# A change to a kernel

A Trainium2 kernel in Tile. Each change is traced through the code before it is run; then its result is given, and at the end why.

## The inputs

From the reference program:

~~~python
D_MODEL = 1024
BATCH = 1
SEQ = 1024
DEPTH = 2
GRID_W = 64
CTX_LEN = 256
HEAD_DIM = 64
M_HEADS = 4
M_WIDTH = M_HEADS * HEAD_DIM
NA_HEADS = 8
NA_WIDTH = NA_HEADS * HEAD_DIM
LRU_WIDTH = D_MODEL - M_WIDTH - NA_WIDTH
LRU_BLOCKS = 4
LRU_BLOCK = LRU_WIDTH // LRU_BLOCKS
N_GATES = 4 * M_HEADS
M_COLS = 4 * M_WIDTH + N_GATES
NA_COLS = 3 * NA_WIDTH
LRU_COLS = 2 * LRU_WIDTH
IN_COLS = M_COLS + NA_COLS + LRU_COLS
MLP_HIDDEN = 4 * D_MODEL
CHUNK = 64
WIN_R_MAX = 8
WIN_C = 16
RPB_R = 2 * WIN_R_MAX - 1
RPB_C = 2 * WIN_C - 1
CONV_W = 4
CONV_LEFT = 2
LRU_C = 8.0
ROPE_BASE = 10000.0
EPS = 1e-6
kernel_name = 'hybrid_mlstm_natten_rglru_dit_block'
~~~

The reference program's inputs, by name, type and shape:

~~~text
x: float32 [1, 1024, 1024]
c: float32 [1, 1024]
ctx: float32 [1, 256, 1024]
c_ctx: float32 [1024]
w_mod: float32 [2, 1024, 6144]
b_mod: float32 [2, 6144]
norm1_g: float32 [2, 1024]
norm2_g: float32 [2, 1024]
w_in: float32 [2, 1024, 3088]
mlstm_gate_b: float32 [2, 4, 4]
mlstm_norm_g: float32 [2, 256]
na_q_norm_g: float32 [2, 64]
na_k_norm_g: float32 [2, 64]
na_rpb: float32 [2, 8, 15, 31]
lru_conv_w: float32 [2, 4, 256]
lru_conv_b: float32 [2, 256]
lru_w_a: float32 [2, 2, 4, 64, 64]
lru_b_a: float32 [2, 2, 256]
lru_w_x: float32 [2, 2, 4, 64, 64]
lru_b_x: float32 [2, 2, 256]
lru_lambda: float32 [2, 2, 256]
w_out: float32 [2, 1024, 1024]
w_mlp1: float32 [2, 1024, 4096]
w_mlp2: float32 [2, 4096, 1024]
~~~

## The kernel

This version passes the check below. Parts that the changes do not touch are left out, as marked.

~~~python
import math
from contextlib import ExitStack, nullcontext
from types import SimpleNamespace
import numpy as np
import concourse.bass as bass
import concourse.tile as tile
from concourse import mybir
from concourse._compat import with_exitstack
F32 = mybir.dt.float32
F32R = mybir.dt.float32r
I32 = mybir.dt.int32
BF16 = mybir.dt.bfloat16
AF = mybir.ActivationFunctionType
OP = mybir.AluOpType
AX = mybir.AxisListType
PSUM = bass.MemoryType.PSUM
DRAM = bass.MemoryType.DRAM
P = 128
# ... lines 19 to 21 left out
NCTX = 256
NLAT = 1024
NTOK = NCTX + NLAT
# ... lines 25 to 31 left out
BLKS = [(0, 256, True), (256, 512, False), (768, 512, False)]
def host_consts():
    t = np.arange(NLAT)
    row = (t // 64).astype(np.float32)
# ... lines 36 to 45 left out
    cs = np.stack([np.tile(cos.T, (2, 1)), np.tile(sin.T, (2, 1))], axis=1)
    ident = np.eye(P, dtype=np.float32)
    flip = np.ascontiguousarray(ident[::-1])
# ... lines 49 to 53 left out
    for ct, (q0, k0) in enumerate(((0, 0), (16, 8), (48, 32))):
        for icp in range(16):
            qc = q0 + 15 - icp
            w0 = min(max(qc - 8, 0), 48)
            kc = k0 + np.arange(32)
# ... lines 59 to 76 left out
def backbone_kernel(ctx: ExitStack, tc: tile.TileContext, I, out, dbg=None):
    nc = tc.nc
    dbg = dbg if dbg is not None else {}
    pe, dve, act, pool, sp = nc.tensor, nc.vector, nc.scalar, nc.gpsimd, nc.sync
# ... lines 81 to 87 left out
    def nm(s):
        seq[0] += 1
        return f"{s}_{seq[0]}"
# ... lines 91 to 96 left out
    sm = ctx.enter_context(tc.tile_pool(name="sm", bufs=2))
# ... lines 98 to 102 left out
    def bank(tag):
        if len(tag) > 1:
            turn[tag] = turn.get(tag, -1) + 1
            tag = tag[turn[tag] % len(tag)]
        return ps.tile([P, 512], F32, name=nm("ps" + tag), tag="ps" + tag, bufs=PSB[tag])
    idj = cp.tile([P, 2, P], F32, name="idj")
    sp.dma_start(idj, I["k_idj"])
    ident = idj[:, 0]
    flip = idj[:, 1]
# ... lines 112 to 136 left out
        for _ in range(3):
# ... lines 138 to 149 left out
    def load_w(src, shape, early=False):
# ... lines 151 to 157 left out
        for i, s_ in enumerate(srcs):
# ... lines 159 to 165 left out
    def w_fm(w, l, c0, r0=0, kt=KT, cols=P):
# ... lines 167 to 208 left out
    def mod_step(l, j, rawpool, bufs, ptag, i=None):
# ... lines 210 to 220 left out
        if i == 3:
# ... lines 222 to 225 left out
            tv = t.rearrange("p (i g v) -> p i v g", i=4, g=4)[:, :, 0:2]
# ... lines 227 to 234 left out
            else:
                dve.tensor_reduce(mo, tv, axis=AX.X, op=OP.add)
                dve.tensor_tensor(mo, mo, cols_l[l][:, 13 + j:17 + j].unsqueeze(2).to_broadcast([P, 4, 2]),
# ... lines 238 to 240 left out
    def mod_pairs(l, j0, j1, rawpool, ptag):
        for j in range(j0, j1, 2):
            raws = []
            for i in range(2):
                raw = rawpool.tile([P, KT, P], F32, name=nm("mr"), tag="mr", bufs=2)
                sp.dma_start(raw, I["w_mod"][l, :, (j + i) * P:(j + i + 1) * P].rearrange("(k p) c -> p k c", p=P))
                raws.append(raw)
            yield
            if j % 4 == 0:
                macc[0] = bank(ptag)
# ... lines 251 to 259 left out
            if j % 4 == 2:
                s = raws[0][:, 0:4]
                dve.tensor_copy(s, t.rearrange("p (i c) -> p i c", i=4))
                for i in range(4):
                    pe.transpose(t[:, i * P:(i + 1) * P], s[:, i], ident)
                mo = modt[l][:, j - 2:j + 2]
                dve.tensor_reduce(mo, t.rearrange("p (i g v) -> p i v g", i=4, g=4)[:, :, 0:2], axis=AX.X, op=OP.add)
                dve.tensor_tensor(mo, mo, cols_l[l][:, 14 + j:18 + j].unsqueeze(2).to_broadcast([P, 4, 2]), op=OP.add)
    msum = []
    def mod_step_e(l, j, rawpool, bufs):
# ... lines 270 to 275 left out
        for v in range(nv):
            a = rawpool.tile([P, P], F32, name=nm("ma"), tag="ma", bufs=4)
            s = cact[:, :, v:v + 1]
            dve.tensor_scalar(a, raw[:, 0], s[:, 0], None, op0=OP.mult)
            for k in range(1, KT):
                dve.scalar_tensor_tensor(a, raw[:, k], s[:, k], a, op0=OP.mult, op1=OP.add)
            msum.append(a)
# ... lines 283 to 285 left out
    def mod_sum(l, j, ns):
        t = bank("c")
        with tc.issue_after(lastpe[0]):
            for i in range(4):
                pe.transpose(t[:, i * P:(i + 1) * P], msum[i], ident)
# ... lines 291 to 293 left out
        dve.tensor_tensor(mo, mo, cols_l[l][:, 16 + j:16 + j + ns].unsqueeze(2).to_broadcast([P, ns, nv]), op=OP.add)
    modq = []
    def tick(n=1):
        d = None
        for _ in range(n):
# ... lines 299 to 308 left out
    def mod_scale(l, which, k0=0, k1=KT):
        nv = 1 if l == DEPTH - 1 and which == 1 else 2
        if k0 == 0:
            scl[l, which] = cp.tile([P, KT, nv], F32, name=f"scl{l}{which}")
        g = cols_l[l][:, 64 + 8 * which + k0:64 + 8 * which + k1]
        sc = modt[l][:, 8 + 24 * which + k0:8 + 24 * which + k1, 0:nv]
        dve.scalar_tensor_tensor(scl[l, which][:, k0:k1], sc, 1.0, g.unsqueeze(2).to_broadcast([P, k1 - k0, nv]),
                                 op0=OP.add, op1=OP.mult)
    def xhat_tiles(bi):
        n = BLKS[bi][1]
        xp = [p_ for n_, _, p_ in xbs if n_ == ("B" if bi == 2 else "A")][0]
# ... lines 320 to 322 left out
    def stat_add(acc, bi, xk, k, tp):
        off, n, _ = BLKS[bi]
        if k == 0:
            if not acc:
                acc["all"] = tp.tile([P, NTOK], F32, name=nm("acc"), tag="yr")
# ... lines 328 to 333 left out
    def stat_of(acc, bi):
        nt = BLKS[bi][1] // P
        st = bank("c")
        for i in range(nt):
            pe.transpose(st[:, i * P:(i + 1) * P], acc[bi][:, i * P:(i + 1) * P], ident)
        s = sm.tile([P, nt], F32, name=nm("st"), tag="st")
        dve.tensor_reduce(s, st[:, :nt * P].rearrange("p (i c) -> p i c", i=nt), axis=AX.X, op=OP.add)
        return s
    def norm_block(l, which, bi, xt, ss, tp, res, acc=None):
        n = BLKS[bi][1]
        nt = n // P
        v = 1 if BLKS[bi][2] else 0
        SH = modt[l][:, 24 * which:24 * which + 8]
        rs = rsqrt_mean(ss, nt, 1.0 / D, f"nr{nt}")
        rb = bank("b")
        for i in range(nt):
            pe.transpose(rb[:, i * P:(i + 1) * P], rs[:, i:i + 1].to_broadcast([P, P]), ident)
# ... lines 351 to 353 left out
        for k in range(KT):
            if not acc:
                t = tp.tile([P, 512], F32, name=nm("nt"), tag="nsq", bufs=3)[:, :n]
            elif k % 2:
                t = acc[bi]
            else:
                t = bank("b")[:, :n]
            dve.scalar_tensor_tensor(t, xt[:, k], A[:, k, v:v + 1], rb[:, :n], op0=OP.mult, op1=OP.mult)
            act.activation(hi[:, k], t, AF.Identity, bias=SH[:, k, v:v + 1])
            dve.scalar_tensor_tensor(lo[:, k], t, SH[:, k, v:v + 1], hi[:, k].bitcast(F32),
                                     op0=OP.add, op1=OP.subtract)
            yield
    def run(g):
        for _ in g:
            pass
    wseq = [0]
    def wbank():
        wseq[0] += 1
        return bank("pqaaa")
    def proj_fm(w, X, blks, evac, ks=None, banks="pq"):
        ks = ks or list(range(KT))
        for bi in blks:
            n = BLKS[bi][1]
            t = bank(banks)
# ... lines 378 to 384 left out
    def proj_tm(ws, cols, X, toks, evac, banks="pq"):
        for tt in toks:
            bi = 0 if tt < 2 else (1 if tt < 6 else 2)
            o = tt * P - BLKS[bi][0]
            t = bank(banks)
# ... lines 390 to 415 left out
    with tc.tile_pool(name="entry", bufs=1, reuse_waits="tile") as rp:
# ... lines 417 to 420 left out
        for k in range(0, KT, 2):
            modq.extend((0, j, qp if k == 2 else rp, 5, "pq", i) for i, j in enumerate((k, k + 1, k + 8, k + 9)))
        ssx = rp.tile([P, 10], F32, name=nm("ssx"), tag="ssx")
        def x_tile(bi, i):
            off, n, isc = BLKS[bi]
            xin = rp.tile([P, D], F32, name=nm("xin"), tag="xin", bufs=3)
            src = I["ctx"][0, i * P:(i + 1) * P] if isc else I["x"][0, off - NCTX + i * P:off - NCTX + (i + 1) * P]
            d = sp.dma_start(xin, src)
            for hf in range(2):
                t = bank("a")
                for k in range(4):
                    pe.transpose(t[:, k * P:(k + 1) * P], xin[:, (hf * 4 + k) * P:(hf * 4 + k + 1) * P], ident)
# ... lines 433 to 436 left out
                else:
                    act.activation(dst, srcp, AF.Copy)
# ... lines 439 to 446 left out
        for n_, t_ in enumerate(first):
            x_tile(*t_)
            d = tick(((0,0,0,0,0,0))[n_]) or d
# ... lines 450 to 453 left out
        tg = [[bank("a"), bank("a")], [bank("a"), bank("c")]]
        done = sum((0,0,0,0,0,0))
        for k in range(KT):
            if k % 2 == 0:
                n_ = max(0, min(16, 4 * (k // 2 + 1 + 2)) - done)
                d = tick(n_) or d
                done += n_
# ... lines 461 to 464 left out
            for ct in range(2):
                for bi in (0, 1):
                    n = BLKS[bi][1]
                    for i, (a, b) in enumerate(((0, 0), (0, 1), (1, 0))):
# ... lines 469 to 474 left out
        hold.append(d)
# ... lines 476 to 492 left out
    def tab_expand(l):
        rd, ed = R_d[l], E_d[l]
        for ct, o in enumerate((0, -8, -16)):
            for h in range(8):
                pool.dma_start(ed[h * 16:(h + 1) * 16, ct],
                               bass.AP(tensor=rd.tensor, offset=rd.offset + h * 23 * 64 + 16 + o,
                                       ap=[[1, 16], [64, 23], [1, 32]]))
    def tab_rows(l):
        ed = E_d[l]
        for ct in range(3):
            for h in range(8):
                pool.dma_start(T_d[l][h, ct].rearrange("(a b) n -> a b n", a=8),
                               bass.AP(tensor=ed.tensor, offset=ed.offset + h * 16 * 2208 + ct * 736,
                                       ap=[[32, 8], [2208, 16], [1, 512]]))
    for l in range(DEPTH):
# ... lines 508 to 512 left out
        gq = sm.tile([P, 1], F32, name=nm("gq"), tag="gq")
        dve.scalar_tensor_tensor(gq, cols[:, 102:103], 0.125, cols[:, 103:104], op0=OP.mult, op1=OP.mult)
        nssq = {kd: cp.tile([P, 10, 8], F32, name=nm("ssq"), tag="ssq" + kd, bufs=2) for kd in "qk"}
        rsn = {}
        mods = [iter(())]
        mcount = [0]
        def na_proj(grp, c0, dst, toks, stat):
            ws = [load_w(win[l, h_ * 512:(h_ + 1) * 512, c0 + grp * 256:c0 + grp * 256 + 256]
                         .rearrange("(k p) c -> p k c", p=P), (4, 256), h_ == 0) for h_ in range(2)]
            def ev(t, tt):
                u = sm.tile([P, 256], F32, name=nm("uev"), tag="uev", bufs=4)
                act.activation(u, t, AF.Copy)
                sp.dma_start(dst[tt * P:(tt + 1) * P, grp * 256:(grp + 1) * 256], u)
                if stat is not None:
                    sq = sm.tile([P, 256], F32, name=nm("usq"), tag="uev", bufs=4)
                    act.activation(sq, t, AF.Square)
                    dve.tensor_reduce(stat[:, tt, grp * 4:grp * 4 + 4], sq.rearrange("p (h e) -> p h e", h=4),
                                      axis=AX.X, op=OP.add)
                mcount[0] += 1
                if mcount[0] % 3 == 0:
                    next(mods[0], None)
            proj_tm(ws, 256, X, toks, ev)
        def na_group(grp):
            na_proj(grp, C_NK, u_nk[l], ALLT, nssq["k"])
            na_proj(grp, C_NQ, u_nq[l], QT, nssq["q"])
            na_proj(grp, C_NV, u_nv[l], ALLT, None)
            for kd, toks in (("q", QT), ("k", ALLT)):
                t0 = toks[0]
                x = sm.tile([P, 10, 4], F32, name=nm("sx"), tag="sx")
                ti = sm.tile([P, 10, 4], I32, name=nm("si"), tag="si")
                z = sm.tile([P, 10, 4], F32, name=nm("sz"), tag="sz")
                y = cp.tile([P, 10, 4], F32, name=nm("rsn"), tag=f"rsn{kd}{grp}")
                dve.tensor_scalar(x[:, t0:], nssq[kd][:, t0:, grp * 4:grp * 4 + 4], 1.0 / 64, EPS,
                                  op0=OP.mult, op1=OP.add)
                rsqrt(x[:, t0:], ti[:, t0:], z[:, t0:], y[:, t0:])
                rsn[kd, grp] = y
# ... lines 549 to 560 stand in the diff
                    n = b - a
                    w = n * P
                    ut = npl.tile([P, 4, P], F32, name=nm("ut"), tag="ut", bufs=2)
                    sp.dma_start(ut[:, :n], udr[l][a * P:b * P, hp * P:(hp + 1) * P]
# ... lines 565 to 571 stand in the diff
                            pos = n - 1 - i
                            tv = t.rearrange("p (b i c) -> p i b c", b=4, i=8)[:, 2 * pos:2 * pos + 2]
                            pe.transpose(tv, ut[:, i], flip)
                        else:
                            pe.transpose(t[:, i * P:(i + 1) * P], ut[:, i], ident)
# ... lines 577 to 645 stand in the diff
                for qt in range(2):
# ... lines 647 to 662 stand in the diff
                        S.append(s_)
                    def yd(t, r, qt=qt):
                        act.activation(yr[:, qt * P:(qt + 1) * P], t, AF.Copy)
# ... lines 666 to 672 stand in the diff
                    hh = hp * 2 + e
                    td = T_d[l]
                    tb_ = npl.tile([P, 2, 384], F32, name=nm("tab"), tag="tab", bufs=4)
                    sp.dma_start(tb_, bass.AP(tensor=td.tensor, offset=td.offset + (hh * 3 + ct) * P * 512,
                                              ap=[[512, P], [128, 2], [1, 384]]))
                    tv = tb_.rearrange("p s (r c) -> p (s r) c", c=32)
                    pool.tensor_add(tv, tv, crm[ct].rearrange("p (r c) -> p r c", c=32))
# ... lines 680 to 710 stand in the diff
                        for e in range(2):
# ... lines 712 to 729 stand in the diff
                            dst = yr[:, NCTX:].rearrange("p (r c) -> p r c", c=64)[:, 8 * g:8 * g + 8, cs]
                            act.activation(dst, tv, AF.Copy)
# ... lines 732 to 738 stand in the diff
            if not last:
                sp.dma_start(yT_d[l][y0:y0 + P, 0:768], yr[:, 0:768])
            else:
                sp.dma_start(yT_d[l][y0:y0 + P, NCTX:768], yr[:, NCTX:768])
            sp.dma_start(yT_d[l][y0:y0 + P, 768:], yr[:, 768:])
        with tc.tile_pool(name=f"m1_{l}", bufs=1, reuse_waits="tile") as m1:
            phase(f"lru_in{l}")
            with tc.tile_pool(name=f"lru_{l}", bufs=1, reuse_waits="tile") as lp, \
                    tc.tile_pool(name=f"mA_{l}", bufs=1, reuse_waits="tile") as m2:
                PADN = 1286
                CVN = 1283
                xpad = []
                evs = []
                gws = []
                gw_ = lp.tile([P, 2, 2, 2, P], F32, name=nm("gw"), tag="gw")
                gst = lp.tile([P, 2, 2, 2, 64], F32, name=nm("gst"), tag="gst")
                pool.memset(gw_, 0.0)
                for gi, wn in enumerate(("lru_w_a", "lru_w_x")):
                    for ct in range(2):
                        sp.dma_start(gst[:, ct, gi], I[wn][l, :, 2 * ct:2 * ct + 2].rearrange("d b i o -> (b i) d o"))
                for b in range(2):
                    r = slice(64 * b, 64 * b + 64)
                    pool.tensor_copy(gw_[r, :, :, :, r], gst[r])
                gws = [gw_[:, ct] for ct in range(2)]
                for ct in range(2):
                    xpd = lp.tile([P, PADN], F32, name=nm("xpad"), tag="xpad", bufs=2)
                    xpad.append(xpd)
                    dve.memset(xpd[:, 0:2], 0.0)
                    dve.memset(xpd[:, 258:261], 0.0)
                    dve.memset(xpd[:, 1285:1286], 0.0)
                    def ev(t, bi, xpd=xpd):
                        off, n, isc = BLKS[bi]
                        o = 2 if isc else 261 + off - NCTX
                        act.activation(xpd[:, o:o + n], t, AF.Copy)
                    evs.append(ev)
                evg = []
                for ct in range(2):
                    def ev(t, bi, ct=ct):
                        gate_out(l, ct, t, bi)
                    evg.append(ev)
# ... lines 779 to 795 left out
                dve.scalar_tensor_tensor(e4, lam, -1.0, lam, op0=OP.mult, op1=OP.min)
                act.activation(e4, e4, AF.Exp)
                dve.tensor_scalar(s4, e4, 2.0, None, op0=OP.add)
                dve.reciprocal(s4, s4)
                dve.tensor_mul(s4, s4, e4)
                dve.tensor_mul(q4, s4, s4)
                dve.tensor_scalar(p4, q4, 1.0 / 17.0, 1.0 / 15.0, op0=OP.mult, op1=OP.add)
# ... lines 803 to 806 left out
                dve.tensor_scalar(s4, lam, -1.0, 0.0, op0=OP.mult, op1=OP.max)
                dve.scalar_tensor_tensor(p4, p4, 2.0, s4, op0=OP.mult, op1=OP.add)
                dve.tensor_scalar(sp8, p4, 8.0, None, op0=OP.mult)
                dve.tensor_scalar(nsp8, p4, -8.0, None, op0=OP.mult)
                bh = sm.tile([P, 8], F32, name=nm("bh"), tag="bh")
                dve.tensor_scalar(bh, cols[:, 90:98], 0.5, None, op0=OP.mult)
                dve.tensor_scalar(sp8, sp8, 0.5, None, op0=OP.mult)
                dve.tensor_scalar(nsp8, nsp8, 0.5, None, op0=OP.mult)
                for ct in range(2):
                    xpd = xpad[ct]
                    cv = lp.tile([P, CVN], F32, name=nm("cv"), tag="cv", bufs=1)
                    dve.tensor_scalar(cv, xpd[:, 0:CVN], cols[:, 80 + ct:81 + ct], cols[:, 88 + ct:89 + ct],
                                      op0=OP.mult, op1=OP.add)
                    for j in range(1, 4):
                        dve.scalar_tensor_tensor(cv, xpd[:, j:j + CVN], cols[:, 80 + 2 * j + ct:81 + 2 * j + ct], cv,
                                                 op0=OP.mult, op1=OP.add)
                    gw = gws[ct]
                    h = []
                    for d in range(2):
                        c4 = d * 2 + ct
                        gates = []
                        for gi in range(2):
                            gt = lp.tile([P, CVN], F32, name=nm("gt"), tag="r" if gi == 0 else "i", bufs=1 + gi)
                            gates.append(gt)
                            bcol = 4 * gi + c4
                            for (o, n) in ((0, 512), (512, 512), (1024, 259)):
                                t = bank("a")
                                pe.matmul(t[:, :n], gw[:, gi, d], cv[:, o:o + n], start=True, stop=True)
                                act.activation(gt[:, o:o + n], t[:, :n], AF.Tanh, bias=bh[:, bcol:bcol + 1], scale=0.5)
                        r, i_ = gates
                        v = lp.tile([P, CVN], F32, name=nm("lv"), tag="v", bufs=1)
                        act.activation(v, r, AF.Tanh, scale=sp8[:, c4:c4 + 1], bias=sp8[:, c4:c4 + 1])
                        act.activation(r, r, AF.Exp, scale=nsp8[:, c4:c4 + 1], bias=nsp8[:, c4:c4 + 1])
                        a2 = lp.tile([P, CVN], F32, name=nm("a2"), tag="xpad", bufs=2)
                        dve.tensor_mul(a2, r, r)
                        dve.scalar_tensor_tensor(v, a2, 1.0, v, op0=OP.add, op1=OP.mult)
                        dve.scalar_tensor_tensor(i_, i_, 1.0, cv, op0=OP.add, op1=OP.mult)
                        act.activation(v, v, AF.Sqrt, scale=0.25)
                        dve.tensor_mul(v, v, i_)
                        if d == 0:
                            dve.tensor_tensor_scan(i_[:, 0:256], r[:, 0:256], v[:, 0:256], 0.0,
                                                   op0=OP.mult, op1=OP.add)
                            dve.tensor_tensor_scan(i_[:, 259:1283], r[:, 259:1283], v[:, 259:1283], i_[:, 255:256],
                                                   op0=OP.mult, op1=OP.add)
                        else:
                            dve.tensor_tensor_scan(i_[:, 255::-1], r[:, 255::-1], v[:, 255::-1], 0.0,
                                                   op0=OP.mult, op1=OP.add)
                            dve.tensor_tensor_scan(i_[:, 1282:258:-1], r[:, 1282:258:-1], v[:, 1282:258:-1],
                                                   i_[:, 0:1], op0=OP.mult, op1=OP.add)
                        h.append(i_)
                    y0 = 256 + ct * P
                    segs = ((259, 1024, NCTX),) if last else ((0, 256, 0), (259, 1024, NCTX))
                    for (o, n, to) in segs:
                        s = slice(o, o + n)
                        g = lp.tile([P, NLAT], F32, name=nm("g"), tag="xpad", bufs=2)
                        sp.dma_start(g[:, :n], gt_d[l][ct * P:(ct + 1) * P, to:to + n])
                        dve.tensor_add(h[0][:, s], h[0][:, s], h[1][:, s])
                        dve.tensor_mul(h[0][:, s], h[0][:, s], g[:, :n])
                        sp.dma_start(yT_d[l][y0:y0 + P, to:to + n], h[0][:, s])
# ... lines 866 to 868 left out
                qT = [m1.tile([P, NTOK], F32, name=f"qT{l}{p_}", tag=f"qT{p_}") for p_ in range(2)]
                kT = [m1.tile([P, NTOK], F32, name=f"kT{l}{p_}", tag=f"kT{p_}") for p_ in range(2)]
# ... lines 871 to 876 left out
                sp.dma_start(gbias, bass.AP(tensor=gb.tensor, offset=gb.offset + l * 16, ap=[[0, P], [1, 16]]))
                mg = m2.tile([P, 256], F32, name=nm("mg"), tag="mg")
                gg = I["mlstm_norm_g"]
                sp.dma_start(mg, bass.AP(tensor=gg.tensor, offset=gg.offset + l * 256, ap=[[0, P], [1, 256]]))
                pool.tensor_scalar(mg, mg, 0.5, None, op0=OP.mult)
# ... lines 882 to 894 left out
                def ev_og(t, tt):
                    gp = gpad.rearrange("p f (d r) -> p f d r", d=2)
                    for d in range(2):
                        s = slot(d, tt)
                        dst = gp[:, :, d, 0:44].rearrange("p f (h s) -> p f h s", s=11)[:, :, :, s]
                        src = t[:, 256 + 8 * d:264 + 8 * d].rearrange("p (f h) -> p f h", f=2)
                        bsrc = gbias[:, 8 * d:8 * d + 8].rearrange("p (f h) -> p f h", f=2)
                        dve.tensor_add(dst, src, bsrc)
                    if tt in QT:
                        og = sm.tile([P, 256], F32, name=nm("og"), tag="uev", bufs=4)
                        act.activation(og, t[:, 0:256], AF.Tanh, scale=0.5)
                        dve.scalar_tensor_tensor(og, og, 1.0, mg, op0=OP.add, op1=OP.mult)
# ... lines 907 to 909 left out
                def qk_proj(dst, c0, scale, blks):
                    def ev(t, bi):
                        off, n, isc = BLKS[bi]
                        if isc:
                            act.activation(dst[:, off:off + n], t, AF.Copy, scale=scale)
                            tick()
                            return
                        lo_ = off - NCTX
                        raw = m2.tile([P, 512], F32, name=nm("rraw"), tag="rraw", bufs=1)
                        shf = m2.tile([P, 512], F32, name=nm("rshf"), tag="rshf", bufs=1)
                        act.activation(raw, t, AF.Copy, scale=scale)
# ... lines 921 to 926 left out
                    proj_fm(w_fm(win, l, c0), X, blks, ev, banks="pqbb")
                for p_ in range(2):
                    qk_proj(kT[p_], C_MK + p_ * P, 0.125, [0, 1, 2] if p_ == 0 else [2, 1, 0])
                w2v = [load_w(win[l, h_ * 512:(h_ + 1) * 512, C_MV:C_MV + 256].rearrange("(k p) c -> p k c", p=P),
                              (4, 256), h_ == 0) for h_ in range(2)]
                def ev_v(t, tt):
                    act.activation(v1[:, tt, :, 0:64], t.rearrange("p (h e) -> p h e", h=4), AF.Copy)
                    tick()
                proj_tm(w2v, 256, X, ALLT, ev_v, "pqbb")
                for p_ in range(2):
                    qk_proj(qT[p_], C_MQ + p_ * P, 1.0, QB if p_ == 0 else QB[::-1])
                tick(64)
                tab_rows(l)
            with tc.tile_pool(name=f"m2_{l}", bufs=1, reuse_waits="tile") as m2:
# ... lines 941 to 945 left out
                tg = bank("c")
                pe.transpose(tg[:, 0:P], gpad[:, 0], ident)
                pe.transpose(tg[:, P:2 * P], gpad[:, 1], ident)
                ig = row("ig")
                fg = row("r0")
# ... lines 951 to 953 left out
                dve.scalar_tensor_tensor(lf, fg, -1.0, fg, op0=OP.mult, op1=OP.min)
                act.activation(lf, lf, AF.Exp)
                act.activation(lf, lf, AF.Ln, bias=ones[:, 0:1])
                dve.scalar_tensor_tensor(lf, fg, 0.0, lf, op0=OP.min, op1=OP.subtract)
                bc = row("bc")
                ml = row("ml")
                for d in range(2):
                    pr = slice(64 * d, 64 * d + 64)
                    fs = slice(None, None, 1 if d == 0 else -1)
                    dve.tensor_tensor_scan(bc[pr, fs], ones[pr, fs], lf[pr, fs], 0.0, op0=OP.mult, op1=OP.add)
                    dve.tensor_tensor_scan(ml[pr, fs], lf[pr, fs], ig[pr, fs], NEG, op0=OP.add, op1=OP.max)
                ends = sm.tile([P, 3], F32, name=nm("ends"), tag="ends")
                for d in range(2):
                    pr = slice(64 * d, 64 * d + 64)
# ... lines 968 to 970 left out
                tb = bank("c")
                for i in range(2):
                    pe.transpose(tb[:, i * P:(i + 1) * P], ends[:, i:i + 1].to_broadcast([P, P]), ident)
# ... lines 974 to 980 left out
                mend = row("r0")
# ... lines 982 to 984 left out
                dve.tensor_tensor_reduce(out=scr[:, :P - 1], in0=mend[:, :P - 1], in1=ident[:, 1:P], scale=1.0,
                                         scalar=0.0, op0=OP.mult, op1=OP.add, accum_out=mprev)
# ... lines 987 to 992 left out
                for d in range(2):
                    pr = slice(64 * d, 64 * d + 64)
                    e_ = P - 1 if d == 0 else 0
                    dve.tensor_copy(ends[pr, 2:3], arow[pr, e_:e_ + 1])
                wi = row("r0")
# ... lines 998 to 1001 left out
                act.activation(emm, mrow, AF.Exp, scale=-1.0)
# ... lines 1003 to 1005 left out
                for d in range(2):
                    pr = slice(64 * d, 64 * d + 64)
                    e_ = P - 1 if d == 0 else 0
                    dve.tensor_copy(wo[pr], wi[pr, e_:e_ + 1])
                tw = bank("c")
                pe.transpose(tw[:, 0:P], wo.to_broadcast([P, P]), ident)
                pe.transpose(tw[:, P:2 * P], erow, ident)
                pe.transpose(tw[:, 2 * P:3 * P], wsr, ident)
                pe.transpose(tw[:, 3 * P:4 * P], emm, ident)
# ... lines 1015 to 1025 left out
                for i in range(9):
                    for d in range(2):
                        c = order[d][i]
                        tk = bank("a")
                        for p_ in range(2):
                            pe.transpose(tk[:, p_ * P:(p_ + 1) * P], kT[p_][:, c * P:(c + 1) * P], ident)
                        kw = m2.tile([P, 4, 64], F32, name=nm("kw"), tag="kw", bufs=2)
                        dve.tensor_mul(kw, tk[:, 0:256].rearrange("p (h e) -> p h e", h=4),
                                       rows4(wsT, d, c).unsqueeze(2).to_broadcast([P, 4, 64]))
                        td = bank("b")
                        for p_ in range(2):
                            pe.matmul(td[:, p_ * 130:(p_ + 1) * 130],
                                      kw[:, 2 * p_:2 * p_ + 2].rearrange("p h e -> p (h e)"),
                                      v1[:, c, 2 * p_:2 * p_ + 2].rearrange("p h e -> p (h e)"),
                                      start=True, stop=True)
                        for p_ in range(2):
                            for j in range(2):
                                pr = slice(64 * j, 64 * j + 64)
                                dst = CS[pr, d, p_, i, j * 65:j * 65 + 65]
                                upd = td[pr, p_ * 130 + j * 65:p_ * 130 + j * 65 + 65]
                                if i == 0:
                                    dve.tensor_copy(dst, upd)
                                else:
                                    r = rix(d, 2 * p_ + j, c)
# ... lines 1050 to 1059 left out
                for gch in grp:
                    hst = m2.tile([P, 5, 256], F32, name=nm("hst"), tag="hst", bufs=1)
                    ssq = sm.tile([P, 5, 4], F32, name=nm("ssq"), tag="ssq")
                    for gi, c in enumerate(gch):
                        ab = m2.tile([P, 2, 4, P], F32, name=nm("ab"), tag="ab", bufs=2)
                        wb = m2.tile([P, 2, 2, P], F32, name=nm("wb"), tag="wb", bufs=1)
                        for d in range(2):
# ... lines 1067 to 1070 left out
                            for j in range(2):
                                sp.dma_start(wb[64 * j:64 * j + 64, d],
                                               bass.AP(tensor=ra.tensor,
                                                       offset=ra.offset + P * P + (d * 64 + s + 11 * j) * P,
                                                       ap=[[0, 64], [22 * P, 2], [1, P]]))
                        tS = [bank("a"), bank("a")]
# ... lines 1077 to 1092 left out
                        for d in range(2):
# ... lines 1094 to 1096 left out
                            to = bank("b")
# ... lines 1098 to 1110 left out
                            den = tov[:, :, 64]
# ... lines 1112 to 1150 left out
        for hp in range(1):
# ... lines 1152 to 1169 left out
        def oproj(Y, blks, half, wide, evac, pre=None):
            for c2 in range(4):
                cs = slice(c2 * 256, c2 * 256 + 256)
# ... lines 1173 to 1191 left out
        with tc.tile_pool(name=f"na_{l}", bufs=1, reuse_waits="tile") as npl, \
                tc.tile_pool(name=f"yh_{l}", bufs=1, side=sides[0], reuse_waits="tile") as yp:
            def ev_half(t, bi, ct):
# ... lines 1195 to 1197 left out
                src = xT_d[ct * P:(ct + 1) * P, off:off + n]
# ... lines 1199 to 1259 left out
        with tc.tile_pool(name=f"mlp_{l}", bufs=1, reuse_waits="tile") as rp:
# ... lines 1261 to 1288 left out
            def mlp_group(part, g, ng=None):
# ... lines 1290 to 1306 left out
                for c2 in range(KT // 2):
# ... lines 1308 to 1311 left out
                    for cc in range(2):
                        ct = c2 * 2 + cc
                        for bi in part:
# ... lines 1315 to 1328 left out
                            if last and g == NG - 1:
                                off = BLKS[bi][0] - NCTX
                                to = bank("b")
# ... lines 1332 to 1370 left out
def kernel(**inputs):
# ... lines 1372 to 1384 left out
    for i, (shape, dtype) in enumerate(_OUTS):
        dt = _mybir.dt.from_np(_np.dtype(dtype))
        outs.append(nc.dram_tensor(f"out_{i}_dram", shape, dt, kind="ExternalOutput").ap())
# ... lines 1388 to 1391 left out
~~~

## The check

Each version is built for the chip and then run in the instruction-level simulator with its race detector on. The run must end, and the outputs must be finite and agree with the reference within bounds. A version can fail by a data race, a semaphore race, a deadlock, NaN or inf, wrong values, a read of memory that it has not written, or a refusal by the build. The simulator fills memory that was never written with NaN and refuses most reads of bytes that still belong to an earlier tile. Tile gives a tile its slot at its first write; tiles of one tag take their slots in the order in which the code first writes them, while other ready work may be reordered; a deadlock over slots is found when the kernel is built.

## Change 1, to the kernel above

~~~diff
--- before.py
+++ after.py
@@ -549,12 +549,9 @@
         def na_prep(hp, npl, stacks):
             grp = hp // 2
             h0 = (hp % 2) * 2
-            QS = [npl.tile([P, NTOK], F32R, name=nm("QS"), tag="QS%d" % (hp % 2), bufs=2) for _ in range(2)]
-            KH = [npl.tile([P, NTOK], F32R, name=nm("KH"), tag="KH%d" % (hp % 2), bufs=2) for _ in range(2)]
-            KL = [npl.tile([P, NTOK], F32R, name=nm("KL"), tag="KL%d" % (hp % 2), bufs=2) for _ in range(2)]
-            stacks += [QS, KH, KL]
-            own = [slice(0, 64), slice(64, 128)]
-            oth = [slice(64, 128), slice(0, 64)]
+            QH, QL, KH, KL = (npl.tile([P, NTOK], F32R, name=nm(n_), tag=n_, bufs=2)
+                              for n_ in ("QH", "QL", "KH", "KL"))
+            stacks += [QH, QL, KH, KL]
             for kd, udr, toks in (("k", u_nk, ALLT), ("q", u_nq, QT)):
                 segs = [(0, 2), (2, 6), (6, 10)] if toks[0] == 0 else [(2, 6), (6, 10)]
                 for (a, b) in segs:
@@ -565,7 +562,7 @@
                                  .rearrange("(t p) c -> p t c", p=P))
                     uv = ut[:, :n].rearrange("p t (e d) -> p t e d", e=2)
                     dve.tensor_mul(uv, uv, rsn[kd, grp][:, a:b, h0:h0 + 2].unsqueeze(3).to_broadcast([P, n, 2, 64]))
-                    t = bank("b" if hp < 1 else "bbq")
+                    t = bank("b")
                     rev = kd == "q" and a >= 2
                     for i in range(n):
                         if rev:
@@ -577,69 +574,53 @@
                     o = a * P if not rev else NCTX + NLAT - (b - 2) * P
                     cs = slice(o, o + w)
                     if kd == "k":
-                        for e in range(2):
-                            act.activation(KH[e][own[e], cs], t[own[e], :w], AF.Copy)
-                            dve.tensor_sub(KL[e][own[e], cs], t[own[e], :w], KH[e][own[e], cs].bitcast(F32))
+                        act.activation(KH[:, cs], t[:, :w], AF.Copy)
+                        dve.tensor_sub(KL[:, cs], t[:, :w], KH[:, cs].bitcast(F32))
                     else:
-                        ql = npl.tile([P, 512], F32R, name=nm("ql"), tag="ql", bufs=2)
-                        for e in range(2):
-                            act.activation(QS[e][own[e], cs], t[own[e], :w], AF.Copy, scale=gq[own[e]])
-                            dve.scalar_tensor_tensor(ql[own[e], :w], t[own[e], :w], gq[own[e]],
-                                                     QS[e][own[e], cs].bitcast(F32), op0=OP.mult, op1=OP.subtract)
-                            sp.dma_start(QS[e][oth[e], cs].bitcast(F32), ql[own[e], :w].bitcast(F32))
-                    if kd == "k" and b == 10:
-                        for e in range(2):
-                            sp.dma_start(KH[e][oth[e]].bitcast(F32), KH[e][own[e]].bitcast(F32))
-                            sp.dma_start(KL[e][oth[e]].bitcast(F32), KL[e][own[e]].bitcast(F32))
+                        act.activation(QH[:, cs], t[:, :w], AF.Copy, scale=gq)
+                        dve.scalar_tensor_tensor(QL[:, cs], t[:, :w], gq, QH[:, cs].bitcast(F32),
+                                                 op0=OP.mult, op1=OP.subtract)
                     yield
-        def softmax_pv(npl, S, den, tiles, vals, permT, ydst):
-            PT = npl.tile([P, 2, 5, P], F32, name=nm("PT"), tag="PT", bufs=2)
-            nt = len(tiles)
-            if nt == 2:
-                groups = [[(0, 0), (0, 1), (1, 0), (1, 1)]]
-            else:
-                groups = [[(0, i) for i in range(4)], [(1, i) for i in range(4)], [(0, 4), (1, 4)]]
-            for gi, gr in enumerate(groups):
-                t = bank("bbq")
-                for j, (e, i) in enumerate(gr):
-                    o, w = tiles[i]
-                    pe.transpose(t[:w, j * P:(j + 1) * P], S[e][:, o:o + w], permT)
-                if len(gr) == 2:
-                    act.activation(PT[:, :, 4], t[:, 0:2 * P].rearrange("p (k q) -> p k q", q=P), AF.Copy)
+        HL = ((0, 0), (1, 0), (0, 1))
+        own = [slice(0, 64), slice(64, 128)]
+        def softmax_pv(npl, S, den, w, loc, vc, permT, ydst):
+            PT = npl.tile([P, 10, P], F32, name=nm("PT"), tag="PT", bufs=3)
+            tl = [(e, i * w, w) for e in range(2) for i in range(3)] if w else []
+            tl += [(e, 3 * w + i * P, P) for e in range(2) for i in range(2)]
+            o = 10 - len(tl)
+            for a, b, on_dve in ((0, 4, False), (4, 6, False), (6, 10, bool(w))):
+                if a < o:
                     continue
-                if nt == 2:
-                    act.activation(PT[:, :, 0:2], t.rearrange("p (e k q) -> p e k q", e=2, q=P), AF.Copy)
-                    continue
-                e = gi
-                j = 0
-                while j < 4:
-                    j2 = j
-                    w = tiles[j][1]
-                    while j2 < 4 and tiles[j2][1] == w:
-                        j2 += 1
-                    src = t[:w, j * P:j2 * P].rearrange("p (k q) -> p k q", q=P)
-                    if e == 0:
-                        act.activation(PT[:w, e, j:j2], src, AF.Copy)
-                    else:
-                        dve.tensor_copy(PT[:w, e, j:j2], src)
-                    j = j2
-            dve.reciprocal(den, den)
+                t = bank("b")
+                h = tl[a - o][2]
+                for j in range(a, b):
+                    e, c, _ = tl[j - o]
+                    pe.transpose(t[:h, (j - a) * P:(j - a + 1) * P], S[e][:, c:c + h], permT)
+                src = t[:h, 0:(b - a) * P].rearrange("p (k q) -> p k q", q=P)
+                if on_dve:
+                    dve.tensor_copy(PT[:h, a:b], src)
+                else:
+                    act.activation(PT[:h, a:b], src, AF.Copy)
             rb_ = npl.tile([P, 2, 64], F32, name=nm("rb"), tag="rb", bufs=2)
-            dve.tensor_copy(rb_, den.unsqueeze(2).to_broadcast([P, 2, 64]))
+            dve.reciprocal(rb_, den.unsqueeze(2).to_broadcast([P, 2, 64]))
             to = bank("c")
             pe.transpose(to[:, P:2 * P], rb_.rearrange("p e d -> p (e d)"), permT)
-            for i in range(nt):
-                w = tiles[i][1]
+            n = len(loc) + 2
+            for i in range(n):
                 for e in range(2):
-                    pe.matmul(to[64 * e:64 * e + 64, :P], vals[i][:w, 64 * e:64 * e + 64], PT[:w, e, i],
-                              start=(i == 0), stop=(i == nt - 1))
+                    if i < len(loc):
+                        v, p_ = loc[i][:w, own[e]], PT[:w, 3 * e + i]
+                    else:
+                        c = i - len(loc)
+                        v, p_ = vc[:, c, own[e]], PT[:, 6 + 2 * e + c]
+                    pe.matmul(to[own[e], :P], v, p_, start=(i == 0), stop=(i == n - 1))
             ydst(to[:, :P], to[:, P:2 * P])
         anchors = []
         def new_den():
             return sm.tile([P, 2], F32, name=nm("den"), tag="den", bufs=4)
         def na_att(hp, npl, stacks, yr, side):
-            QS, KH, KL = stacks
-            VC = npl.tile([P, 2, P], F32, name=nm("VC"), tag="VC", bufs=1)
+            Q_, K_ = stacks[0:2], stacks[2:4]
+            VC = npl.tile([P, 2, P], F32, name=nm("VC"), tag="VC", bufs=2)
             uv = u_nv[l]
             sp.dma_start(VC, uv[0:NCTX, hp * P:(hp + 1) * P].rearrange("(t p) c -> p t c", p=P))
             if not last:
@@ -647,16 +628,17 @@
                     tS = bank("a")
                     S = []
                     den = new_den()
-                    for e in range(2):
-                        for i, K_ in enumerate((KH, KL)):
-                            anchor = pe.matmul(tS[:, e * 256:(e + 1) * 256], QS[e][:, qt * P:(qt + 1) * P],
-                                               K_[e][:, 0:256], start=(i == 0), stop=(i == 1))
+                    tS = [tS, bank("q")]
+                    for i, (a, c) in enumerate(HL):
+                        for e in range(2):
+                            anchor = pe.matmul(tS[e][:, 0:256], Q_[a][own[e], qt * P:(qt + 1) * P],
+                                               K_[c][own[e], 0:256], start=(i == 0), stop=(i == 2))
                     anchors.append(anchor.ins)
                     for e in range(2):
                         s_ = npl.tile([P, 640], F32, name=nm("S"), tag="S", bufs=4)
                         nmx = sm.tile([P, 1], F32, name=nm("nmx"), tag="nmx", bufs=4)
                         mx = sm.tile([P, 1], F32, name=nm("mx"), tag="mx", bufs=4)
-                        sv = tS[:, e * 256:(e + 1) * 256]
+                        sv = tS[e][:, 0:256]
                         dve.tensor_reduce(mx, sv, axis=AX.X, op=OP.max)
                         dve.tensor_scalar(nmx, mx, -1.0, None, op0=OP.mult)
                         act.activation(s_[:, :256], sv, AF.Exp, bias=nmx, accum_out=den[:, e:e + 1])
@@ -666,7 +648,7 @@
                         dve.tensor_mul(yr[:, qt * P:(qt + 1) * P], yr[:, qt * P:(qt + 1) * P], r)
                     side()
                     phase(f"na_att{l}")
-                    softmax_pv(npl, S, den, [(0, P), (P, P)], [VC[:, 0], VC[:, 1]], ident, yd)
+                    softmax_pv(npl, S, den, 0, [], VC, ident, yd)
             for ct, bs in enumerate(((0,), (1, 2), (3,))):
                 tab = []
                 for e in range(2):
@@ -680,31 +662,35 @@
                     tab.append(tb_)
                 for b in bs:
                     VB = npl.tile([P, 4, P], F32, name=nm("VB"), tag="VB", bufs=3)
-                    c0 = (0, 8, 24, 32)[b]
+                    cw = (24, 32, 32, 24)[b]
+                    kc = (0, 8, 24, 40)[b]
+                    k0 = 8 if b == 3 else 0
+                    nr = 12
+                    w = 4 * cw
+                    nl = 3 * w
                     for r in range(4):
-                        sp.dma_start(VB[r * 32:(r + 1) * 32],
+                        sp.dma_start(VB[r * cw:(r + 1) * cw],
                                      bass.AP(tensor=uv.tensor,
-                                             offset=uv.offset + (NCTX + r * 64 + c0) * 512 + hp * P,
-                                             ap=[[512, 32], [4 * 64 * 512, 4], [1, P]]))
+                                             offset=uv.offset + (NCTX + r * 64 + kc) * 512 + hp * P,
+                                             ap=[[512, cw], [4 * 64 * 512, 4], [1, P]]))
                     for g in range(2):
-                        nr = 11 if g == 0 else 12
-                        nl = nr * 32
-                        r0 = 0 if g == 0 else 4
-                        kc = (0, 8, 24, 32)[b]
+                        r0 = 4 * g
                         qo = NCTX + (1 - g) * 512 + (3 - b) * P
-                        tC = bank("a")
-                        tL = []
-                        for e in range(2):
-                            tl = bank("a")
-                            tL.append(tl)
-                            for i, K_ in enumerate((KH, KL)):
-                                kv = K_[e][:, NCTX:].rearrange("p (r c) -> p r c", c=64)[:, r0:r0 + nr, kc:kc + 32]
-                                pe.matmul(tl[:, :nl].rearrange("p (r c) -> p r c", c=32), QS[e][:, qo:qo + P], kv,
-                                          start=(i == 0), stop=(i == 1))
-                        for e in range(2):
-                            for i, K_ in enumerate((KH, KL)):
-                                anchor = pe.matmul(tC[:, e * 256:(e + 1) * 256], QS[e][:, qo:qo + P],
-                                                   K_[e][:, 0:256], start=(i == 0), stop=(i == 1))
+                        tL = [bank("a"), bank("a")]
+                        tC = [bank("a"), bank("q")]
+                        def local(e, i):
+                            a, c = HL[i]
+                            kv = K_[c][own[e], NCTX:].rearrange("p (r c) -> p r c", c=64)[:, r0:r0 + nr, kc:kc + cw]
+                            return pe.matmul(tL[e][:, :nl].rearrange("p (r c) -> p r c", c=cw),
+                                             Q_[a][own[e], qo:qo + P], kv, start=(i == 0), stop=(i == 2))
+                        def context(e, i):
+                            a, c = HL[i]
+                            return pe.matmul(tC[e][:, 0:256], Q_[a][own[e], qo:qo + P],
+                                             K_[c][own[e], 0:256], start=(i == 0), stop=(i == 2))
+                        for x in (local, context):
+                            for i in range(3):
+                                x(0, i)
+                                anchor = x(1, i)
                         anchors.append(anchor.ins)
                         S = []
                         den = new_den()
@@ -712,18 +698,17 @@
                             s_ = npl.tile([P, 640], F32, name=nm("S"), tag="S", bufs=4)
                             m1_ = sm.tile([P, 1], F32, name=nm("m1"), tag="m1", bufs=4)
                             m2_ = sm.tile([P, 1], F32, name=nm("m2"), tag="m2", bufs=4)
-                            dve.tensor_tensor_reduce(out=s_[:, 0:nl], in0=tL[e][:, :nl],
-                                                     in1=tab[e][:, 1 - g, 0:nl],
-                                                     scale=-1.0, scalar=3.0e38, op0=OP.add, op1=OP.min,
+                            tv = tab[e][:, 1 - g].rearrange("p (r c) -> p r c", c=32)[:, :, k0:k0 + cw]
+                            dve.tensor_tensor_reduce(out=s_[:, 0:nl].rearrange("p (r c) -> p r c", c=cw),
+                                                     in0=tL[e][:, :nl].rearrange("p (r c) -> p r c", c=cw),
+                                                     in1=tv, scale=-1.0, scalar=3.0e38, op0=OP.add, op1=OP.min,
                                                      accum_out=m1_)
-                            dve.tensor_tensor_reduce(out=s_[:, nl:nl + 256], in0=tC[:, e * 256:(e + 1) * 256],
+                            dve.tensor_tensor_reduce(out=s_[:, nl:nl + 256], in0=tC[e][:, 0:256],
                                                      in1=zcol.to_broadcast([P, 256]), scale=-1.0, scalar=m1_,
                                                      op0=OP.add, op1=OP.min, accum_out=m2_)
                             act.activation(s_[:, :nl + 256], s_[:, :nl + 256], AF.Exp, bias=m2_, scale=-1.0,
                                            accum_out=den[:, e:e + 1])
                             S.append(s_)
-                        tiles = [(i * P, min(P, nl - i * P)) for i in range(3)] + [(nl, P), (nl + P, P)]
-                        vals = [VB[:, i + g] for i in range(3)] + [VC[:, 0], VC[:, 1]]
                         def yd(t, r, b=b, g=g):
                             cs = slice(16 * b, 16 * b + 16)
                             tv = t.rearrange("p (r c) -> p r c", r=8)
@@ -732,7 +717,7 @@
                             dve.tensor_mul(dst, dst, r.rearrange("p (r c) -> p r c", r=8))
                         side()
                         phase(f"na_att{l}")
-                        softmax_pv(npl, S, den, tiles, vals, flip, yd)
+                        softmax_pv(npl, S, den, w, [VB[:, i + g] for i in range(3)], VC, flip, yd)
             if hp == 3:
                 return
             y0 = 512 + hp * P
~~~

### Trace

1. The hunks in order.
   - `na_prep`: QS/KH/KL pairs with parity tags become QH, QL, KH, KL, one `[P, NTOK]` F32R tile each, `bufs=2`. `ql` and the copying DMAs go. The bank is always "b".
   - `softmax_pv`: new signature, PT `[P,10,P]` with `bufs=3`, banks "b", reciprocal straight into `rb_`.
   - `na_att`: `Q_`/`K_` slices of `stacks`, VC `bufs=2`.
   - Context queries: scores move from halves of one "a" bank to one "a" bank and one "q" bank, with three K=64 matmuls per head.
   - Latent queries: `cw`, `kc`, `k0`, `nr = 12`, `w`, `nl`, new VB layout, tL in two "a" banks, tC in "a" and "q".
   - Reduction: 3-D views of the table and scores. The call passes `w` and three VB chunks.

2. Who writes QH, QL, KH, KL? For "k", segments (0,2), (2,6), (6,10) write columns 0:256, 256:768 and 768:1280 on all 128 partitions. For "q" in the reversed case, (2,6) gives o=1280-512=768 and (6,10) gives o=256. In the last layer columns 0:256 of Q stay unwritten when QT omits context, but the `qt` loop that reads them is under `if not last`. Latent reads use qo from 256 up. Every read byte has a writer.

3. The removed DMAs filled the `oth` halves. Does anything still read a duplicated half? `local`, `context` and the `qt` loop index only `own[e]` of both operands. Head e of a pair is columns 64e:64e+64 of `ut`, which the transpose puts on those partitions. The waits that left belonged to duplicates that no longer exist.

4. The arithmetic: before, (qh+ql)kh + (qh+ql)kl. HL gives qh·kh + ql·kh + qh·kl. Only ql·kl is lost, a product of two rounding residues, so the numerical change is small. `start=(i==0)` and `stop=(i==2)` match three terms.

5. Do different row tiles meet in one bank? e=0 uses rows 0-63 and e=1 rows 64-127, interleaved, so they may overlap in the array. The Trainium skill (PSUM) says two TensorE writes from different row tiles of one tiling mode into one bank and quadrant collide. Here `tS = [tS, bank("q")]`, `tL = [bank("a"), bank("a")]` and `tC = [bank("a"), bank("q")]` give each e its own live bank. The interleaved groups also cannot clear each other's `has_written` bits. A later occupant of a bank follows the reader's release, and that reader followed the earlier matmuls.

6. Operands of these matmuls: lhsT is `[64,128]` and rhs `[64, N]`, both starting at 0 or both at 64, which are legal row positions. N is 256, 288 (12·24) or 384, so at most 1536 bytes of a 2048-byte bank. Whether float32r has an extra restriction on a 64-row tile, the Trainium skill does not say. It mentions only a forced col_grp, and the output here has all 128 columns of the array.

7. Bank deadlock? Each latent trip needs three "a" and one "q". The old one also held three "a" (tC and two tl), and `bank("bbq")` already used q in this phase. All four are read by the two reductions before later code needs them. `softmax_pv` takes "b" three times, each copied out right after its transposes. Could `mod_pairs` hold q across a `side()`? The ptag in use is left out, but a held single q would already have blocked the old rotation. A held "b" would leave the others turning over if at least two exist; the printed lines do not show PSB.

8. PT indices for w=96. `tl` has six local entries, (e, i·96, 96), then (e, 288+i·128, 128). Group (0,4) holds e0 i0..2 and e1 i0; (4,6) holds e1 i1,2; (6,10) holds the contexts. Reads use `3*e+i` with `:w` and `6+2*e+c`, matching the writes. For w=0 the list has four entries and o=6. The first two groups continue, and (6,10) reads columns 0 and 128. PT partitions 96-127 in local slots are neither written nor read.

9. VB: r=0..3 writes partitions r·cw to (r+1)·cw, chunk t holding key row 4t+r, starting at column kc. Score column (4i+r)·cw+c is key row r0+4i+r with r0=4g, which is chunk i+g, partition r·cw+c. For g=1, i=2 the chunk is 3, the last of four. With cw=24 only 96 partitions are filled, and `loc[i][:w, own[e]]` reads 96.

10. Column windows, from `min(max(qc-8,0),48)` and width 16. b=0 queries 0-15 reach keys 0..22, inside 0..23. b=1 spans 8..38 within 8..39; b=2 spans 24..54 within 24..55. b=3 spans 40..63 and the load covers 40..63. The ct=2 table starts at key 32, so `k0 = 8` gives 40. No valid key is dropped.

11. Row 11 for g=0 is new: `nr` was 11. Queries 0-7 with an eight-row window reach at most row 10, so row 11 must be masked. Its table entry is `tab[:, 1]`, row 11, T row 15. The load of `[1,384]` at offset 128 covers it, and E row a+15 ≤ 22 stays inside 23 rows. The mask add covers all 24 rows of `(s r)`, this one included. The mask content is in left-out lines. A mask is needed row by row because query 7 at key row 11 has in-range relative index 11, as does query 0 at key row 11. The old g=0 rows 8..10 for early queries needed the same rule.

12. Reduction operands: out, in0 and in1 are each `[P,12,cw]`, and tv is a strided slice of a written table. One input is PSUM and one SBUF. S takes nl+256 = 544 or 640 columns of 640. `dve.reciprocal(rb_, ...)` reads a step-0 broadcast, legal as an input. `den` comes from both Exp accumulators.

13. The `to` bank: the transpose fills columns 128:256. Then two groups write columns 0:128 on partitions 0-63 and 64-127, separate quadrants, as K=96 or 128 row work from partition 0. Clearing bits leaves the transposed data intact.

14. Space: with both parities the old tags took 12·5120 + 4096 = 65536 bytes and the new ones 8·5120 = 40960. PT adds 5120 and VC 1024, a net fall. A pool holding only the hp=0 tags would instead grow: 34816 to 40960, plus those 6144. Whether such a pool exists is in left-out lines, and the total cannot be formed.

15. Weighing: no printed line gives a certain fault. The riskiest new access is the pair of row-tiled matmuls at partitions 64-127, closed by the separate banks of `tL` and `tC`. Next comes row 11 for g=0, covered by the 24-row mask add. Residual risk is space in a hidden pool and the unseen mask values. The forecast is that the version passes.

Verdict before the run: it passes the check (chance of passing: 77 in 100).

### Result

The version passed the check. It also gave the right result on a Trainium2 chip.

## Why change 1 passed

A near version failed with a data race:

~~~text
PsumBankConflict: PSUM bank conflict (core 0): PE WRITE(psa_879_5993) and the earlier PE WRITE(psa_879_5993) both use PSUM bank 3, partitions 0-31, and nothing orders them: the earlier instruction is PE instruction #3349 and engine PE is only synchronized with PE instructions through #3342. PSUM collision: two Tensor Engine matmuls from different row tiles (stationary operands at SBUF partitions 0 and 64, tiling mode 64x128) write the same PSUM bank quadrant (partitions 0-127 and 0-127) without ordering. The PE array runs different row tiles of one tiling mode concurrently; on trn2 this is NRT error 1004 (PSUM_COLLISION) at 4 or more fp32 columns per matmul and silently wrong sums at 1-2 col [cut]
~~~

From that version to this one (the hunks that bear on the fault; 2 others are left out):

~~~diff
--- before.py
+++ after.py
@@ -629,5 +629,5 @@
                     S = []
                     den = new_den()
-                    tS = [tS, bank("a")]
+                    tS = [tS, bank("q")]
                     for i, (a, c) in enumerate(HL):
                         for e in range(2):
@@ -677,6 +677,6 @@
                         r0 = 4 * g
                         qo = NCTX + (1 - g) * 512 + (3 - b) * P
-                        tC = bank("a")
                         tL = [bank("a"), bank("a")]
+                        tC = [bank("a"), bank("q")]
                         def local(e, i):
                             a, c = HL[i]
@@ -686,10 +686,10 @@
                         def context(e, i):
                             a, c = HL[i]
-                            return pe.matmul(tC[:, e * 256:(e + 1) * 256], Q_[a][own[e], qo:qo + P],
+                            return pe.matmul(tC[e][:, 0:256], Q_[a][own[e], qo:qo + P],
                                              K_[c][own[e], 0:256], start=(i == 0), stop=(i == 2))
-                        for x, y in ((context, local), (local, context)):
+                        for x in (local, context):
                             for i in range(3):
                                 x(0, i)
-                                anchor = y(1, i)
+                                anchor = x(1, i)
                         anchors.append(anchor.ins)
                         S = []
@@ -704,5 +704,5 @@
                                                      in1=tv, scale=-1.0, scalar=3.0e38, op0=OP.add, op1=OP.min,
                                                      accum_out=m1_)
-                            dve.tensor_tensor_reduce(out=s_[:, nl:nl + 256], in0=tC[:, e * 256:(e + 1) * 256],
+                            dve.tensor_tensor_reduce(out=s_[:, nl:nl + 256], in0=tC[e][:, 0:256],
                                                      in1=zcol.to_broadcast([P, 256]), scale=-1.0, scalar=m1_,
                                                      op0=OP.add, op1=OP.min, accum_out=m2_)
~~~

The easiest place to break is the score matmuls. Each head now contracts over only its own 64 partitions, so `Q_[a][own[0], ...]` and `Q_[a][own[1], ...]` are row tiles at 0 and 64. Both write output partitions 0-127.

The deciding rule is in the Trainium skill's PSUM page and the message. The array runs different row tiles of one tiling mode concurrently, and two of them may not write one bank and quadrant unordered. Disjoint columns do not help.

This version gives each head its own bank: `tS = [tS, bank("q")]`, `tL = [bank("a"), bank("a")]`, `tC = [bank("a"), bank("q")]`. Writes to one live score bank therefore come from one row tile.

The near version kept `tC = bank("a")` and wrote `tC[:, e * 256:(e + 1) * 256]`. Its paired loop put `context(0,i)` beside `local(1,i)`, then `local(0,i)` beside `context(1,i)`. Each adjacent pair used two banks, but only two matmuls stood between `context(0,2)` and `context(1,0)` in the same bank, and neither orders them. The message names one psa tile and stationary operands at 0 and 64. In the printed near code `tC` is the likely tile, since each `tL` and `tS` bank belongs to one head.

The passing kernel before the change shared `tC` safely, because `QS[e]` spanned all 128 partitions for both heads.

The trace in hindsight. The forecast was right. Step 5 decided it, with the real rule and the bank lists.

Step 11 is false in "has in-range relative index 11, as does query 0 at key row 11". The index is key row minus query row plus 7: query 7 gives 11, but query 0 gives 18, outside 0 to 14. Row 11 still needs masking for query 7.

Steps 7, 11 and 14 rested on left-out PSB counts, mask values and pools. The result settles that this version builds without a bank deadlock or lack of space, that the results agree within bounds, and that the 64-row float32r matmuls doubted in step 6 work, on the chip as well.

To carry over. When a matmul over 128 partitions is split into 64-row halves that cover the same output partitions, list every pair of writes from different row tiles. Check that no two unordered ones share a PSUM bank and quadrant, including pairs a few instructions apart and in disjoint columns.
